# A change to a kernel

A Trainium2 kernel in Tile. Each change is traced through the code before it is run; then its result is given, and at the end why.

## The inputs

From the reference program:

~~~python
D_MODEL = 1024
BATCH = 1
SEQ = 128
DEPTH = 1
DEC_BATCH = 1
DEC_SEQ = 1024
PAST_LEN = 128
GRID_W = 64
HEAD_DIM = 64
N_HEADS_A = 8
N_KV_A = 2
N_HEADS_B = 8
N_KV_B = 2
WIDTH_A = N_HEADS_A * HEAD_DIM
WIDTH_B = N_HEADS_B * HEAD_DIM
MIX_WIDTH = WIDTH_A + WIDTH_B
KV_W_A = N_KV_A * HEAD_DIM
KV_W_B = N_KV_B * HEAD_DIM
SPLIT_SIZES = (WIDTH_A, KV_W_A, KV_W_A, WIDTH_A, WIDTH_B, KV_W_B, KV_W_B, WIDTH_B)
SPLIT_IDX = tuple(int(v) for v in np.cumsum(SPLIT_SIZES)[:-1])
IN_WIDTH = int(sum(SPLIT_SIZES))
Q_BLOCK = 128
WINDOW = 128
ROPE_THETA = 10000.0
EPS = 1e-6
NEG_INF = -1e30
kernel_name = "hybrid_parallel_gqa_window_diffusion_step"
_drawn_inputs = setup_inputs
def setup_inputs(seed: int = 0) -> dict:
    key = jax.random.key(seed)
    ks = jax.random.split(key, 20)
    f32 = jnp.float32
    nrm = lambda k, shape, s: jax.random.normal(k, shape, f32) * s
    return {
        "x_prompt": nrm(ks[0], (BATCH, SEQ, D_MODEL), 1.0),
        "x_sample": nrm(ks[1], (DEC_BATCH, DEC_SEQ, D_MODEL), 1.0),
        "cache_k_a": nrm(ks[2], (DEC_BATCH, DEPTH, PAST_LEN, N_KV_A, HEAD_DIM), 1.0),
        "cache_v_a": nrm(ks[3], (DEC_BATCH, DEPTH, PAST_LEN, N_KV_A, HEAD_DIM), 1.0),
        "cache_k_b": nrm(ks[4], (DEC_BATCH, DEPTH, PAST_LEN, N_KV_B, HEAD_DIM), 1.0),
        "cache_v_b": nrm(ks[5], (DEC_BATCH, DEPTH, PAST_LEN, N_KV_B, HEAD_DIM), 1.0),
        "c": nrm(ks[6], (DEC_BATCH, D_MODEL), 1.0),
        "c_ctx": nrm(ks[7], (D_MODEL,), 1.0),
        "w_mod": nrm(ks[8], (DEPTH, D_MODEL, 3 * D_MODEL), 0.02),
        "b_mod": nrm(ks[9], (DEPTH, 3 * D_MODEL), 0.02),
        "norm_gain": 1.0 + nrm(ks[10], (DEPTH, D_MODEL), 0.02),
        "w_in": nrm(ks[11], (DEPTH, D_MODEL, IN_WIDTH), D_MODEL ** -0.5),
        "qn_a": 1.0 + nrm(ks[12], (DEPTH, HEAD_DIM), 0.02),
        "kn_a": 1.0 + nrm(ks[13], (DEPTH, HEAD_DIM), 0.02),
        "qn_b": 1.0 + nrm(ks[14], (DEPTH, HEAD_DIM), 0.02),
        "kn_b": 1.0 + nrm(ks[15], (DEPTH, HEAD_DIM), 0.02),
        "sink_b": nrm(ks[16], (DEPTH, N_HEADS_B), 0.5),
        "w_out": nrm(ks[17], (DEPTH, MIX_WIDTH, D_MODEL), MIX_WIDTH ** -0.5),
    }
def setup_inputs(seed=0):
    import zlib
    import numpy as np
    out = dict(_drawn_inputs(seed))
    spreads = {}
    factors = {'cache_k_a': 8.0,
     'cache_v_a': 8.0,
     'cache_k_b': 7.668,
     'cache_v_b': 6.31,
     'norm_gain': 3.059,
     'qn_a': 8.0,
     'kn_a': 2.791,
     'qn_b': 8.0,
     'kn_b': 3.039,
     'sink_b': 8.0}
    for name, (base, spread) in spreads.items():
        noise = np.random.default_rng([zlib.crc32(name.encode()), seed]).standard_normal(out[name].shape)
        drawn = base * np.exp(spread * noise) if base else spread * noise
        out[name] = __import__('jax').numpy.asarray(drawn.astype(out[name].dtype))
    for name, factor in factors.items():
        out[name] = (out[name] * factor).astype(out[name].dtype)
    return out
~~~

## The kernel

This version passes the check below. Parts that the changes do not touch are left out, as marked.

~~~python
from contextlib import ExitStack
import numpy as np
import concourse.bass as bass
import concourse.tile as tile
from concourse import mybir
from concourse._compat import with_exitstack
F32 = mybir.dt.float32
F32R = mybir.dt.float32r
BF16 = mybir.dt.bfloat16
AF = mybir.ActivationFunctionType
ALU = mybir.AluOpType
AX = mybir.AxisListType
PSUM = bass.MemoryType.PSUM
DRAM = bass.MemoryType.DRAM
P = 128
D = 1024
KT = D // P
HD = 64
NT = 9
TOK = NT * P
NL = 8
GRID_W = 64
THETA = 10000.0
EPS = 1e-6
NEG = -1e30
CQ = {0: 0, 1: 1280}
CG = {0: 768, 1: 2048}
CKV = {0: 512, 1: 1792}
WRAW = 3
PROMPT_AT = 32
KS = (0, 1, 4, 5, 2, 3, 6, 7)
PL_DVE = (4,)
LAG = 3
LEAD = 4
EARLY = (0, 2)
LOADED = 4
NAT_AT = (0, 1, 2, 3)
NAT_FIRST = (0, 1, 2, 3)
MX_AT = (-4, -3, -2, -2, -1, 4, 5, 5, 7, 7, 8, 8)
MX_FIRST = (0, 1, 2, 2, 3, 4, 4, 5, 6, 6, 7, 8)
PH_DVE = 0
MX_END = 10
SPLIT_LAG = 2
WO_LATE = {12: 10, 13: 11, 11: 21, 14: 22, 15: 23}
LATE_RATE = 4
LATE_AT = (6, 7, 8, 9)
WO_STEPS = ((0, 4, 4), (1, 5, 5), (2, 6), (3, 7), (4, 8, 6), (5, 9), (6, 11), (7, 12, 10), (8, 13), (9, 14), (10, 16))
TURN = 2
PUT_LOW = 2
QUERY_AT = (0, 2, 3, 6)
PAD = 2
SECOND_FROM = 5
WARM = (8, 4)
LOADLEAD = 5
OUTRATE = 2.5
PADRATE = 3
POOL_LO = ("gb",)
NOG = 5
PES = 3
GATE_LATE = 2
END_AT = (1, 4, 6, 9)
PROMPT_END = (2, 4, 5, 7)
QTS = 5
PROMPT_LEAD = 4
EX_AT = (2, 2, 5)
ROWS_AT = (1, 1, 4, 6)
KV_ORDER = [0] + list(range(1, NT))
GATE_AT = (3, 7)
QUERY_LAST = (0, 1, 2, 4)
CACHE_AT = 8
VC_AT = 6
ONES_AT = 14
KEY_AT = (1, 3, 4)
KEY_TURN = 3
KEYS = 3
AHEAD = 3
THIRDS = [(0, 512), (512, 768), (768, TOK)]
GROUP = (1, 2, 4)
def place(t):
    return (t - 1) % NT
def in_order(tc, engines=None):
    last = {}
    for ins in tc.nc.cur_bb.bb.instructions:
        e = ins.engine
        if engines is not None and e not in engines:
            continue
        if e in last:
            tc.add_manual_dep(ins, last[e].name,
                              mybir.DependencyInfo(mybir.DependencyClass.NoSync, mybir.DependencyReason.DATA),
                              reason="in_order")
        last[e] = ins
@with_exitstack
def hybrid_step(ctx, tc, x_prompt, x_sample, cache_k_a, cache_v_a, cache_k_b, cache_v_b,
                cols, w_mod_ss, w_mod_g, b_mod, w_in, qn_a, kn_a, qn_b, kn_b, sink_b, w_out,
                k_ident, k_cos, k_sin, k_mask,
                y_prompt, y_sample, new_k_a, new_v_a, new_k_b, new_v_b):
    nc = tc.nc
    x_tile = [x_prompt[0]] + [x_sample[0, P * i : P * i + P, :] for i in range(NL)]
    y_tile = [y_prompt[0]] + [y_sample[0, P * i : P * i + P, :] for i in range(NL)]
    w_in, w_out = w_in[0], w_out[0]
    dram = ctx.enter_context(tc.tile_pool(name="dram", bufs=1, space=DRAM))
    q_dram = [[dram.tile([P, 1024], F32, name=f"qd{t}_{m}") for m in range(2)] for t in range(NT)]
    g_dram = dram.tile([16 * HD, TOK], F32, name="gd")
    gate_row = dram.tile([2, D], F32, name="gate_row")
    r_dram = [dram.tile([4, P], F32, name=f"rd{i}") for i in range(2 * NL)]
    agenda = {}
    now = [0]
    def later(n, f):
        agenda.setdefault(now[0] + n, []).append(f)
    def tick():
        now[0] += 1
        for f in agenda.pop(now[0], ()):
            f()
    ps = ctx.enter_context(tc.tile_pool(name="ps", bufs=1, space=PSUM))
    BANKS = {"A": 2, "B": 2, "C": 2, "D": 1, "E": 1}
    turn = {"mm": 0, "tr": 0}
    mm_tags = ["BAAB"]
    def bank(tag, name):
        return ps.tile([P, 512], F32, tag=tag, name=name, bufs=BANKS[tag])
    def bank_mm(name):
        turn["mm"] += 1
        return bank(mm_tags[0][turn["mm"] % len(mm_tags[0])], name)
    def bank_tr(name):
        turn["tr"] += 1
        return bank("DE"[turn["tr"] % 2], name)
    cst = ctx.enter_context(tc.tile_pool(name="cst", bufs=1))
    ident_r = cst.tile([P, P], F32R, name="ident_r")
    ident_b = cst.tile([P, P], BF16, name="ident_b")
    few = ctx.enter_context(tc.tile_pool(name="few", bufs=1, side="right"))
    sink = few.tile([P, 8], F32, name="sink")
    nsink = few.tile([P, 8], F32, name="nsink")
    mhalf = few.tile([P, 8], F32, name="mhalf")
    nc.vector.memset(mhalf, -0.5)
    m_nat = [few.tile([P, 4], F32R, name=f"m_nat{i}") for i in range(2)]
    diag = few.tile([4, 4], F32, name="diag")
    few.tile([P, 8], F32, name="pad0")
    def rsqrt_mean(pool, ss, n, width, name):
        ms = pool.tile([P, width], F32, tag="ms", name=f"ms_{name}")
        nc.vector.tensor_scalar(ms, ss, 1.0 / n, EPS, op0=ALU.mult, op1=ALU.add)
        r = pool.tile([P, width], F32, tag="rs", name=f"rs_{name}")
        nc.gpsimd.tensor_tensor(r, ms, mhalf[:, :width], op=ALU.pow)
        return r
    p1 = ExitStack()
    hp = ctx.enter_context(tc.tile_pool(name="hT", bufs=1))
    h_tile = {}
    for i, (a, b) in enumerate(THIRDS):
        for lo in range(2):
            for c in range(0, KT, GROUP[i]):
                h_tile[lo, i, c] = hp.tile([P, GROUP[i], b - a], F32R, tag=f"h{lo}{i}{c}", name=f"h{lo}_{i}_{c}")
    def h_at(lo, i, k, to):
        c = k - k % GROUP[i]
        return h_tile[lo, i, c][:, k - c, to]
    def third(ts):
        for i, (a, b) in enumerate(THIRDS):
            if a <= ts.start and ts.stop <= b:
                return i, slice(ts.start - a, ts.stop - a)
    sm = p1.enter_context(tc.tile_pool(name="sm", bufs=1))
    gain4 = sm.tile([P, 4, HD], F32, name="gain4")
    gsw4 = sm.tile([P, 4, HD], F32, name="gsw4")
    a_mod = sm.tile([P, KT, 2], F32, name="a_mod")
    b_col = sm.tile([P, KT, 2], F32, name="b_col")
    silc = sm.tile([P, 16], F32, name="silc")
    sm.tile([P, 16], F32, name="pad1")
    wrp = p1.enter_context(tc.tile_pool(name="wr", bufs=WRAW))
    wp = p1.enter_context(tc.tile_pool(name="w", bufs=8))
    class Weights:
        def __init__(self, cols, tag):
            self.pools = [(wrp, WRAW)] * KT
            self.cols, self.tag, self.hi, self.lo, self.raw = cols, tag, [], [], []
        def load(self):
            k = len(self.raw)
            if k == KT:
                return
            pool, bufs = self.pools[k]
            raw = pool.tile([P, 512], F32, tag="raw", name=f"raw{self.tag}_{k}", bufs=bufs)
            o = 0
            for c0, n in self.cols:
                nc.sync.dma_start(raw[:, o : o + n], w_in[P * k : P * k + P, c0 : c0 + n])
                o += n
            self.raw.append(raw)
        def load_all(self):
            for _ in range(sum(n for _, n in set(self.pools))):
                self.load()
        def split(self, eng=None):
            k = len(self.hi)
            h = wp.tile([P, 512], F32R, tag="whi", name=f"whi{self.tag}_{k}")
            l = wp.tile([P, 512], F32R, tag="wlo", name=f"wlo{self.tag}_{k}")
            nc.scalar.copy(h, self.raw[k])
            eng = eng or (nc.gpsimd if self.tag in POOL_LO and k % 2 else nc.vector)
            eng.tensor_tensor(l, self.raw[k], h, op=ALU.subtract)
            self.hi.append(h)
            self.lo.append(l)
            self.load()
    W_QA = Weights([(CQ[0], 512)], "qa")
    W_QB = Weights([(CQ[1], 512)], "qb")
    W_GA = Weights([(CG[0], 512)], "ga")
    W_KV = Weights([(CKV[0], 256), (CKV[1], 256)], "kv")
    W_GB = Weights([(CG[1], 512)], "gb")
    def project(out, w, t, k):
        i, tok = third(slice(P * place(t), P * place(t) + P))
        nc.tensor.matmul(out, h_at(0, i, k, tok), w.hi[k], start=(k == 0), stop=False)
        nc.tensor.matmul(out, h_at(0, i, k, tok), w.lo[k], start=False, stop=False)
        nc.tensor.matmul(out, h_at(1, i, k, tok), w.hi[k], start=False, stop=(k == KT - 1))
    def gate_products(out, w, ch, ts, k, first=True, last=True, part=None):
        cs = slice(P * ch, P * ch + P)
        if part != 1:
            gate_high(out, w, cs, ts, k, first)
        if part != 0:
            i, to = third(ts)
            nc.tensor.matmul(out, w.hi[k][:, cs], h_at(1, i, k, to), start=False, stop=(k == KT - 1 and last))
    def gate_high(out, w, cs, ts, k, first):
        i, to = third(ts)
        nc.tensor.matmul(out, w.hi[k][:, cs], h_at(0, i, k, to), start=(k == 0 and first), stop=False)
        nc.tensor.matmul(out, w.lo[k][:, cs], h_at(0, i, k, to), start=False, stop=False)
    beside = [0.0, 0.0, []]
    def block(out, mm, nxt, end):
        for half in range(2):
            tick()
            for k in range(4 * half, 4 * half + 4):
                mm(k)
                if end and k >= SPLIT_LAG:
                    nxt.split()
                beside[0] += beside[1]
                while beside[0] >= 1.0 and beside[2]:
                    beside[0] -= 1.0
                    beside[2].pop(0)()
        if end:
            for k in range(SPLIT_LAG):
                nxt.split()
    sg_tile = []
    def put_gates(pg, m, ch, ts):
        n = ts.stop - ts.start
        sg = sg_tile[-1](f"sg{m}_{ch}_{ts.start}")[:, 0:n]
        nc.scalar.activation(sg, pg, AF.Silu)
        r0 = 512 * m + P * ch
        (nc.scalar, nc.sync)[m].dma_start(g_dram[r0 : r0 + P, ts], sg)
    def put_pair(pg, ch):
        sg = sg_tile[-1](f"sgp{ch}")
        nc.scalar.activation(sg, pg, AF.Silu)
        nc.scalar.dma_start(g_dram[P * ch : P * ch + 2 * P, 512:768].rearrange("(c p) n -> p c n", p=P),
                            sg.rearrange("p (c n) -> p c n", c=2))
    def gates(w, m, nxt, thirds):
        pieces = [(ch, slice(a, b)) for a, b in thirds for ch in range(4)]
        for ch, ts in pieces:
            pg = bank_mm(f"pg{m}_{ch}_{ts.start}")[:, 0 : ts.stop - ts.start]
            block(pg, lambda k: gate_products(pg, w, ch, ts, k), nxt, nxt and (ch, ts) == pieces[-1])
            later(1, lambda pg=pg, ch=ch, ts=ts: put_gates(pg, m, ch, ts))
            yield
    FIRST = [1, 2, 3, 4, 5, 6]
    with tc.tile_pool(name="st", bufs=2, side="right") as st:
        ident = st.tile([P, P], F32, name="ident", bufs=1)
# ... lines 252 to 255 left out
        colt = st.tile([P, 48], F32, name="colt", bufs=1)
        nc.sync.dma_start(colt, cols)
        st.tile([P, 16], F32, name="pad3", bufs=1)
        wm = []
        def load_wm(j):
            w = st.tile([P, KT, 2, P], F32, tag="wm", name=f"wm{j}", bufs=3)
            for ks in (slice(0, 4), slice(4, 8)) if j == 0 else (slice(0, 8),):
                nc.sync.dma_start(w[:, ks], w_mod_ss[j][:, ks])
            wm.append(w)
        nc.scalar.activation(silc, colt[:, 0:16], AF.Silu)
        bsc1 = st.tile([P, 8], F32, name="bsc1", bufs=1)
        st.tile([P, 24], F32, name="pad4", bufs=1)
        nc.vector.tensor_scalar(bsc1, colt[:, 32:40], 1.0, None, op0=ALU.add)
        sil2 = silc.rearrange("p (c k) -> p k c", c=2)
        sil32 = st.tile([P, KT, 32], F32, name="sil32", bufs=1)
# ... lines 271 to 273 left out
        def modulate_rows(j):
            pm = pmod[j] = bank_tr(f"pm{j}")
            for k in range(KT):
                a = 32 * (k % 4)
                nc.tensor.matmul(pm[a : a + 32, 0:256], sil32[:, k, :], wm[j][:, k].rearrange("p s n -> p (s n)"),
                                 start=(k < 4), stop=(k >= 4), tile_position=(0, a))
            mrows[j] = st.tile([P, 256], F32, tag="mrows", name=f"mrows{j}")
            (nc.scalar.copy if j > 1 else nc.vector.tensor_copy)(mrows[j], pm[:, 0:256])
        def modulate(j):
            pm = pmod.pop(j)[:, 256:512]
            for s in range(2):
                cs = slice(P * s, P * s + P)
                nc.tensor.transpose(pm[:, cs], mrows[j][:, cs], ident)
            m4 = st.tile([P, 2, 2], F32, tag="m4", name=f"m4_{j}")
            nc.vector.tensor_reduce(m4, pm.rearrange("p (s g c) -> p s c g", s=2, c=32)[:, :, 0:2, :], axis=AX.X,
                                    op=ALU.add)
            nc.vector.tensor_scalar(a_mod[:, j, :], m4[:, 0], bsc1[:, j : j + 1], colt[:, 16 + j : 17 + j],
                                    op0=ALU.add, op1=ALU.mult)
            nc.vector.tensor_scalar(b_col[:, j, :], m4[:, 1], colt[:, 24 + j : 25 + j], None, op0=ALU.add)
        xn, rx, px = {}, {}, {}
        xT = st.tile([P, KT, TOK], F32, name="xT", bufs=1)
        def load_x(t):
            xn[t] = st.tile([P, D], F32, tag="xn", name=f"xn{t}", bufs=4)
            nc.sync.dma_start(xn[t], x_tile[t])
        def squares(t):
            sq = st.tile([P, D], BF16, tag="sq", name=f"sq{t}", bufs=1)
            ss = st.tile([P, 1], F32, tag="ss", name=f"ss{t}")
            nc.scalar.activation(sq, xn[t], AF.Square, accum_out=ss)
            ms = st.tile([P, 1], F32, tag="ms", name=f"msx{t}")
            nc.gpsimd.tensor_scalar(ms, ss, 1.0 / D, EPS, op0=ALU.mult, op1=ALU.add)
            rx[t] = st.tile([P, 1], F32, tag="rs", name=f"rsx{t}", bufs=4)
            nc.gpsimd.tensor_tensor(rx[t], ms, mhalf[:, 0:1], op=ALU.pow)
        def scaled(t):
            nc.vector.tensor_scalar(xn[t], xn[t], rx.pop(t), None, op0=ALU.mult)
        def turned_tile(t, tags, between=None):
            for c in range(2):
                if c and between:
                    between()
                px[t, c] = bank(tags[c], f"px{t}_{c}")
                for i in range(4):
                    k = 4 * c + i
                    nc.tensor.transpose(px[t, c][:, P * i : P * i + P], xn[t][:, P * k : P * k + P], ident)
        def keep(t, c, copy):
            at = slice(P * place(t), P * place(t) + P)
            copy(xT[:, 4 * c : 4 * c + 4, at], px.pop((t, c)).rearrange("p (k n) -> p k n", n=P))
        def modulated(j, t0, n, cond):
            w = P * n
            dst = slice(P * place(t0), P * place(t0) + w)
            i, to = third(dst)
            a, b = (x[:, j, cond : cond + 1] for x in (a_mod, b_col))
            hf = st.tile([P, 512], F32, tag="hf", name=f"hf{j}_{t0}", bufs=3)
            nc.scalar.activation(h_at(0, i, j, to), xT[:, j, dst], AF.Identity, scale=a, bias=b)
            nc.vector.tensor_scalar(hf[:, :w], xT[:, j, dst], a, b, op0=ALU.mult, op1=ALU.add)
            nc.gpsimd.tensor_tensor(h_at(1, i, j, to), hf[:, :w], h_at(0, i, j, to), op=ALU.subtract)
# ... lines 328 to 339 left out
        def warm(n):
            idle = bank("D", "idle")
            for _ in range(n):
                nc.tensor.matmul(idle, ident_b, ident_b.unsqueeze(1).to_broadcast([P, 4, P]), start=True, stop=True)
        second = [x for k in range(KT) for x in ((k, 7, 2, 0), (k, 0, 1, 1))]
        def first_gates(ch, k, part=None):
            gate_products(big[ch], W_GA, ch, slice(0, 512), k, part=part)
        def next_gates(ch, k):
            o = 256 * (ch % 2)
            gate_products(small[ch // 2][:, o : o + 256], W_GA, ch, slice(512, 768), k, ch % 2 == 0, ch % 2 == 1)
        def more():
            if second:
                modulated(*second.pop(0))
# ... lines 353 to 374 left out
        warm(WARM[1])
        big = [bank("AABB"[ch], f"pg0_{ch}_f") for ch in range(4)]
        sg_tile.append(lambda n: st.tile([P, 512], F32, tag="sg", name=n))
        rest = {3: 7, 4: 8, 5: 0}
        for j in range(1, KT + 2):
# ... lines 380 to 387 left out
            if j == 2:
                turned_tile(6, "CC")
                for c in range(2):
                    keep(6, c, copies[c])
                small = [bank("C", f"pg0_{ch}_s") for ch in (0, 2)]
                for k in range(2):
                    modulated(k, 5, 2, 0)
# ... lines 395 to 418 left out
            if j == 1:
                turned_tile(5, "DE")
                for c in range(2):
                    keep(5, c, copies[c])
            if j in rest:
                turned_tile(rest[j], "DE")
                for c in range(2):
                    keep(rest[j], c, copies[c])
# ... lines 427 to 433 left out
            if KT - 2 <= j < KT:
                raw = st.tile([P, KT, 2, P], F32, tag="wm", name=f"raw_qa{j}", bufs=3).rearrange(
# ... lines 436 to 446 left out
        for _ in gates(W_GA, 0, W_QA, THIRDS[2:]):
# ... lines 448 to 460 left out
    def rope_products(pool, qn, nh, tab_c, tab_s, t, name, bufs=2):
        cb = tab_c[:, t - 1, :].unsqueeze(1).to_broadcast([P, nh, HD])
        ra = pool.tile([P, nh, HD], F32, tag="ra", name=f"ra_{name}", bufs=bufs)
        nc.vector.tensor_tensor(ra, qn, cb, op=ALU.mult)
        rb = pool.tile([P, nh, HD], F32, tag="rb", name=f"rb_{name}", bufs=bufs)
        rv = rb.rearrange("p h (b s f) -> p h b s f", s=2, f=16)
        qv = qn.rearrange("p h (b s f) -> p h b s f", s=2, f=16)
        sv = tab_s[:, t - 1, :].rearrange("p (b s f) -> p b s f", s=2, f=16)
        for s in range(2):
            nc.vector.tensor_tensor(rv[:, :, :, s, :], qv[:, :, :, 1 - s, :],
                                    sv[:, :, s, :].unsqueeze(1).to_broadcast([P, nh, 2, 16]), op=ALU.mult)
        return ra, rb
    def rope_tables(pool, which, wait):
        out = []
        for n, src, g in (("tcos", k_cos, gain4), ("tsin", k_sin, gsw4)):
            tab = pool.tile([P, NL, HD], F32, name=f"{n}{which}", bufs=1)
            nc.sync.dma_start(tab, src)
            later(wait, lambda tab=tab, g=g: nc.vector.tensor_tensor(
                tab, tab, g[:, which, :].unsqueeze(1).to_broadcast([P, NL, HD]), op=ALU.mult))
            out.append(tab)
        return out
    with tc.tile_pool(name="qt", bufs=2, side="right") as qt:
        for w in (W_QB, W_KV):
            w.pools = [(qt, KT)] * KT
        sil32 = qt.tile([P, KT, 32], F32, name="sil32g", bufs=1)
# ... lines 486 to 488 left out
        def gate_sum(n, pg):
            for a in range(0, P, 32):
                nc.vector.tensor_tensor(bg[n], pg[a : a + 2], bg[n], op=ALU.add)
            nc.sync.dma_start(gate_row[:, 512 * n : 512 * n + 512], bg[n])
        def gate_rows(n):
            pg = bank_mm(f"pgate{n}")
            for k in range(KT):
                a = 32 * (k % 4)
                nc.tensor.matmul(pg[a : a + 32], sil32[:, k, :], wg[2 * n + k // 4][:, k % 4, :],
                                 start=(k < 4), stop=(k >= 4), tile_position=(0, a))
            later(1, lambda: gate_sum(n, pg))
        def load_wg(i):
            n, b = divmod(i, 2)
            wg.append(qt.tile([P, 4, 512], F32, tag="wg", name=f"wg{i}"))
            nc.sync.dma_start(wg[i], w_mod_g[512 * b : 512 * b + 512, 512 * n : 512 * n + 512].rearrange(
                "(k p) n -> p k n", p=P))
        def query(pq, m, t, tabs, n=1):
# ... lines 506 to 508 left out
            def squares():
                sq = qt.tile([P, 8, HD], F32, tag="sq", name=f"sq{nm}")
                nc.scalar.activation(sq, pqv, AF.Square)
                ss = qt.tile([P, 8], F32, tag="ss", name=f"ss{nm}")
                nc.vector.tensor_reduce(ss, sq, axis=AX.X, op=ALU.add)
                v["r"] = rsqrt_mean(qt, ss, HD, 8, nm)
            def scale():
                qn = qt.tile([P, 8, HD], F32, tag="qn", name=f"qn{nm}")
                nc.vector.tensor_tensor(qn, pqv, v["r"].unsqueeze(2).to_broadcast([P, 8, HD]), op=ALU.mult)
                v["qn"] = qn
                if t:
                    v["rot"] = rope_products(qt, qn, 8, *tabs[m], t, nm)
            def rotated():
                qf = qt.tile([P, 4, 2, HD], F32, tag="qf", name=f"qf{nm}", bufs=3)
                out = qf.rearrange("p h g d -> p g h d")
                pair = lambda a: a.rearrange("p (g h) d -> p g h d", g=2)
                if t:
                    nc.vector.tensor_tensor(out, *(pair(a) for a in v["rot"]), op=ALU.add)
                else:
                    nc.vector.tensor_tensor(
                        out, pair(v["qn"]), gain4[:, 2 * m, :].unsqueeze(1).unsqueeze(1).to_broadcast([P, 2, 4, HD]),
                        op=ALU.mult)
                v["qf"] = qf
            def turned():
                ptq = bank_tr(f"pt{nm}")
                for h in range(4):
                    nc.tensor.transpose(ptq[:, P * h : P * h + P], v["qf"][:, h].rearrange("p g d -> p (g d)"),
                                        ident_r.bitcast(F32))
                qo = [qt.tile([P, 512], F32R, tag=f"qo{i}", name=f"qo{i}{nm}") for i in range(2)]
                nc.scalar.copy(qo[0], ptq)
                put(qo[0], 0)
                later(1, lambda: low(ptq, qo))
            def low(ptq, qo):
                nc.vector.tensor_tensor(qo[1], ptq, qo[0], op=ALU.subtract)
                later(PUT_LOW, lambda: put(qo[1], 1))
            def put(part, i):
                for g in range(2):
                    nc.scalar.dma_start(q_dram[t][m][64 * i : 64 * i + 64, 512 * g : 512 * g + 512],
                                       part[64 * g : 64 * g + 64].bitcast(F32))
# ... lines 548 to 550 left out
        for m in range(2):
            w, nxt = ((W_QA, W_QB), (W_QB, W_KV))[m]
            ts = list(range(1, NT)) + [0]
            for t in ts:
# ... lines 555 to 557 left out
                if (m, t) in ((0, ts[-2]), (1, ts[GATE_AT[0]])):
# ... lines 559 to 561 left out
                    if n == 0:
                        bgt = qt.tile([34, 512], F32, name="bg", bufs=1)
# ... lines 564 to 572 left out
        vc = wrp.tile([P, 512], F32, tag="raw", name="vc")[:, 0:256].rearrange("p (m g d) -> p m g d", m=2, g=2)
# ... lines 574 to 583 left out
    kv = ctx.enter_context(tc.tile_pool(name="kv", bufs=1, side="right"))
    kha = kv.tile([P, 2, 9, P], F32R, name="kha")
    kla = kv.tile([68, 2, 9, P], F32R, name="kla")
    khb = kv.tile([P, 2, 12, P], F32R, name="khb")
    klb = kv.tile([P, 2, 12, P], F32R, name="klb")
    khp = kv.tile([P, 4, P], F32R, name="khp")
    klp = kv.tile([P, 4, P], F32R, name="klp")
    v_hi = kv.tile([P, 2, 20, 2, HD], F32R, name="v_hi")
    v_lo = kv.tile([P, 20, HD], F32R, name="v_lo")
    POS = [0, 2, 3, 5, 6, 8, 9, 11]
    def window(t):
        return (0 if t == 1 else POS[t - 2]), (12 if t == NL else POS[t] + 1)
    def split_values(src, j):
        nc.vector.tensor_tensor(v_lo[:, j : j + 2, :], src[:, 0], v_hi[:, 0, j : j + 2, 0, :], op=ALU.subtract)
        nc.vector.tensor_tensor(v_hi[:, 1, j : j + 2, 1, :], src[:, 1], v_hi[:, 1, j : j + 2, 0, :], op=ALU.subtract)
    with tc.tile_pool(name="kt", bufs=2) as kt:
        W_GB.pools[WRAW : WRAW + 2] = [(kt, 2)] * 2
        sg_tile.append(lambda n: kt.tile([P, 512], F32, tag="kh", name=n, bufs=KEYS))
# ... lines 602 to 609 left out
        for n, src in (("kcos", k_cos), ("ksin", k_sin)):
            tabs.append(kt.tile([P, NL, HD], F32, name=n, bufs=1))
            nc.sync.dma_start(tabs[-1], src)
        def two(a):
            return a.unsqueeze(2).to_broadcast([P, 4, 2, HD])
        def put_keys(k2, blk, idx, nm, n):
            def turned():
# ... lines 617 to 624 left out
                else:
# ... lines 626 to 632 left out
                    else:
                        at = POS[blk - 1]
                        nc.scalar.copy(khb[:, :, at, :], p4[:, 2:4])
                        low.append((klb[:, :, at, :], p4[:, 2:4], khb[:, :, at, :]))
                later(1, lambda: [nc.vector.tensor_tensor(*a, op=ALU.subtract) for a in low])
            later(n + KEY_TURN, turned)
        def put_values(src, t):
            j = 2 * t if t else 18
            nc.scalar.copy(v_hi[:, :, j : j + 2, 0, :], src)
            later(1, lambda: split_values(src, j))
        def key(pk, t, idx):
# ... lines 644 to 646 left out
            def squares():
                sq = kt.tile([P, 2, 2, HD], F32, tag="sq", name=f"sq{nm}", bufs=1)
                nc.scalar.activation(sq, pkv[:, :, 0], AF.Square)
                ss = kt.tile([P, 4], F32, tag="ss", name=f"ss{nm}")
                nc.vector.tensor_reduce(ss, sq.rearrange("p m g d -> p (m g) d"), axis=AX.X, op=ALU.add)
                v["r"] = rsqrt_mean(kt, ss, HD, 4, nm)
                put_values(pkv[:, :, 1], t)
                if t == 0:
                    vn = kt.tile([P, 4, HD], F32, name="vn", bufs=1).rearrange("p (m g) d -> p m g d", m=2)
                    nc.scalar.copy(vn, pkv[:, :, 1])
                    for m in range(2):
                        nc.sync.dma_start((new_v_a, new_v_b)[m][0, 0], vn[:, m])
            def scale():
                kn = kt.tile([P, 4, HD], F32, tag="kn", name=f"kn{nm}", bufs=1)
                for m in range(2):
                    for g in range(2):
                        i = 2 * m + g
                        nc.vector.scalar_tensor_tensor(kn[:, i], pkv[:, m, 0, g], v["r"][:, i : i + 1],
                                                       gain4[:, 2 * m + 1, :], op0=ALU.mult, op1=ALU.mult)
                v["kn"] = kn
                if t:
                    v["rot"] = rope_products(kt, kn, 4, *tabs, t, nm, 1)
            def final():
                k2 = kt.tile([P, 4, 2, HD], F32, tag="kh", name=f"k2{nm}", bufs=KEYS)
                if t:
                    nc.vector.tensor_tensor(k2, *(two(a) for a in v["rot"]), op=ALU.add)
                else:
                    nc.vector.tensor_copy(k2, two(v["kn"]))
                    for m in range(2):
                        nc.sync.dma_start((new_k_a, new_k_b)[m][0, 0], k2[:, 2 * m : 2 * m + 2, 0])
                put_keys(k2, t if t else -1, idx, nm, 0)
                tick_now()
            for d, f in zip(KEY_AT, (squares, scale, final)):
                later(d, f)
        def tick_now():
            for f in agenda.pop(now[0], ()):
                f()
        def cached():
            k2 = kt.tile([P, 4, 2, HD], F32, tag="kh", name="k2c", bufs=KEYS)
            nc.scalar.copy(k2, two(kc))
            put_keys(k2, 0, 0, "c", 0)
            tick_now()
# ... lines 689 to 702 left out
        later(1, lambda: sg_tile.append(lambda n: wrp.tile([P, 512], F32, tag="raw", name=n)))
        mm_tags[0] = "BC"
        for _ in range(4):
            next(gb)
    qs = ctx.enter_context(tc.tile_pool(name="qs", bufs=2, side="right"))
    qs.tile([P, 8], F32, name="pad2", bufs=1)
    qp = ctx.enter_context(tc.tile_pool(name="qp", bufs=2, side="right"))
    units = [(t, m, g) for t in range(1, NT) for g in range(2) for m in range(2)]
    units[PROMPT_AT:PROMPT_AT] = [(0, m, g) for g in range(2) for m in range(2)]
    NU = len(units)
# ... lines 713 to 715 left out
    def u_load(i):
        t, m, g = units[i]
        more = i % QTS > 3
        qt_ = (qp2[0] if more else qp).tile([P, 512], F32R, tag="qt", name=f"qt{i}", bufs=QTS - 4 if more else 4)
        nc.sync.dma_start(qt_.bitcast(F32), q_dram[t][m][:, 512 * g : 512 * g + 512])
        qtile[i] = qt_
    def max_items(i):
        t, m, g = units[i]
        out = []
        def item(h, b):
            if h == 0 and b == 0:
                mxtile[i] = qs.tile([P, 4, 3], F32, tag="mx", name=f"mx{i}", bufs=3)
            mx = mxtile[i]
            lhs = qtile[i][:, P * h : P * h + P]
            pm = bank("A", f"pmx{i}_{h}_{b}")
            if t == 0:
                for h in range(4):
                    hs = slice(P * h, P * h + P)
                    nc.tensor.matmul(pm[:, hs], qtile[i][:, hs], khp[:, g, :], start=True, stop=True)
                nc.vector.tensor_reduce(mx[:, :, 0], pm.rearrange("p (h n) -> p h n", h=4), axis=AX.X, op=ALU.max)
            else:
                nc.tensor.matmul(pm[:, 0:384], lhs, kha[:, g, 3 * b : 3 * b + 3, :], start=True, stop=True)
                nc.vector.tensor_reduce(mx[:, h, b : b + 1], pm[:, 0:384], axis=AX.X, op=ALU.max)
        def finish():
            qb_ = qp.tile([68, 512], F32R, tag="qb", name=f"qb{i}", bufs=2)
            nc.sync.dma_start(qb_[0:64, :].bitcast(F32), q_dram[t][m][0:64, 512 * g : 512 * g + 512])
            qbtile[i] = qb_
            mx = mxtile.pop(i)
            mn = m_nat[i // 2 % 2]
            if t > 0:
                m4 = qs.tile([P, 4], F32, tag="m4", name=f"m4{i}", bufs=3)
                nc.vector.tensor_reduce(m4, mx, axis=AX.X, op=ALU.max)
            else:
                m4 = mx[:, :, 0]
            nc.vector.tensor_scalar(mn, m4, -1.0, None, op0=ALU.mult)
            later(TURN, transpose)
        def transpose():
            pt = bank("A", f"ptm{i}")
            nc.tensor.transpose(pt[0:4, 0:P].bitcast(F32R), m_nat[i // 2 % 2], ident_r)
            nc.vector.tensor_tensor(qbtile[i][64:68, :].rearrange("p (h n) -> p h n", h=4),
                                    pt[0:4, 0:P].unsqueeze(1).to_broadcast([4, 4, P]),
                                    diag.unsqueeze(2).to_broadcast([4, 4, P]), op=ALU.mult)
        for h in range(4 if t else 1):
            for b in range(3 if t > 0 else 1):
                out.append(lambda h=h, b=b: item(h, b))
        return out, finish
    def weight_items(i):
        t, m, g = units[i]
        v = {}
        def small(name):
            return qs.tile([P, 4], F32, tag=name, name=f"{name}{i}")
        def first(n):
            if t:
                penat[i] = qp2[0].tile([P, 4, 512], F32, tag="pen", name=f"pen{i}")[:, :, 0:n]
            else:
                penat[i] = w3.tile([P, 512], F32, tag="pe", name=f"pen{i}", bufs=PES).rearrange(
                    "p (h n) -> p h n", h=4)
            for x in ("nm", "sum", "ex", "inv"):
                v[x] = small(x)
        def exp(h, s, scale):
            nc.scalar.activation(penat[i][:, h], s, AF.Exp, bias=v["nm"][:, h : h + 1], scale=scale,
                                 accum_out=v["sum"][:, h : h + 1])
        def item(h):
# ... lines 779 to 782 left out
            lhs = qtile[i][:, P * h : P * h + P]
            s = bank("A", f"sn{i}_{h}")[:, 0:n]
            nc.tensor.matmul(s, lhs, khb[:, g, p0:p1_, :], start=True, stop=False)
            nc.tensor.matmul(s, lhs, klb[:, g, p0:p1_, :], start=False, stop=True)
# ... lines 787 to 790 left out
        def prompt():
            first(P)
            s = bank("A", f"sn{i}")
            for h in range(4):
                hs = slice(P * h, P * h + P)
                nc.tensor.matmul(s[:, hs], qtile[i][:, hs], khp[:, 2 + g, :], start=True, stop=False)
                nc.tensor.matmul(s[:, hs], qtile[i][:, hs], klp[:, 2 + g, :], start=False, stop=True)
            mx = small("mx4")
            nc.vector.tensor_reduce(mx, s.rearrange("p (h n) -> p h n", h=4), axis=AX.X, op=ALU.max)
            nc.vector.scalar_tensor_tensor(v["nm"], mx, -1.0, nsink[:, 4 * g : 4 * g + 4], op0=ALU.mult, op1=ALU.min)
            for h in range(4):
                exp(h, s[:, P * h : P * h + P], 1.0)
        def finish():
            nc.gpsimd.tensor_tensor(v["ex"], v["nm"], sink[:, 4 * g : 4 * g + 4], op=ALU.add)
            if t:
                later(EX_AT[0], sinks)
                later(EX_AT[1], total)
                later(EX_AT[2], divide)
            else:
                sinks()
                later(1, total)
                later(1, divide)
        def sinks():
            nc.scalar.activation(v["ex"], v["ex"], AF.Exp)
        def total():
            nc.gpsimd.tensor_tensor(v["sum"], v["sum"], v["ex"], op=ALU.add)
        def divide():
            nc.vector.reciprocal(v["inv"], v["sum"])
            if t == 0:
                for h in range(4):
                    nc.vector.tensor_scalar(penat[i][:, h], penat[i][:, h], v["inv"][:, h : h + 1], None, op0=ALU.mult)
                return
            later(ROWS_AT[0], turned)
            later(ROWS_AT[1], put)
            later(ROWS_AT[2], rows)
            later(ROWS_AT[3], lambda: nc.gpsimd.tensor_tensor(sgl[i], sgl[i], v["rows"], op=ALU.mult))
        def turned():
            v["pt"] = bank("A", f"pti{i}")[0:4, 0:P]
            nc.tensor.transpose(v["pt"], v["inv"], ident_r.bitcast(F32))
        def put():
            iv = spare[0:4, 512 : 512 + P]
            nc.scalar.copy(iv, v["pt"])
            nc.sync.dma_start(r_dram[i // 2], iv)
        def rows():
            v["rows"] = spare[:, 512:768].rearrange("p (c n) -> p c n", c=2)
            for s in range(2):
                nc.sync.dma_start(v["rows"][HD * s : HD * s + HD],
                                  r_dram[i // 2].rearrange("(c s) n -> s c n", s=2)[s : s + 1].to_broadcast([HD, 2, P]))
        return ([lambda h=h: item(h) for h in range(4)] if t else [prompt]), finish
    wo_raw, wo_parts, wo_big = {}, {}, {}
    STAGE = {0: (1, 0, 7), 1: (0, 0, 7), 2: (1, 0, 6), 3: (0, 0, 6), 4: (1, 0, 7), 5: (0, 0, 7), 6: (1, 0, 7),
             7: (0, 1, 6), 8: (1, 1, 6), 9: (1, 1, 4), 10: (0, 1, 6)}
    def h_slot(lo, i, c, name):
        t = hp.tile([P, GROUP[i], THIRDS[i][1] - THIRDS[i][0]], F32R, tag=f"h{lo}{i}{c}", name=name)
        return t.rearrange("p k n -> p (k n)")
    def load_wo(i, pool=None):
        n, k = divmod(i, KT)
        if i in STAGE:
            wo_raw[i] = h_slot(*STAGE[i], f"wraw{i}").bitcast(F32)
        else:
            wo_raw[i] = pool.tile([P, 512], F32, tag="yt", name=f"wraw{i}")
        nc.sync.dma_start(wo_raw[i], w_out[P * k : P * k + P, 512 * n : 512 * n + 512])
    def wo_place(lo, i):
        if i < 8:
            return h_slot(lo, 0, i, f"wo{lo}_{i}")
        if i < 12:
            return h_slot(lo, 1, 2 * (i - 8), f"wo{lo}_{i}")
        a, o = divmod(4 * lo + i - 12, 3)
        if a not in wo_big:
            wo_big[a] = h_slot(a // 2, 2, 4 * (a % 2), f"wo_big{a}")
        return wo_big[a][:, 512 * o : 512 * o + 512]
    def split_wo(i):
        raw = wo_raw.pop(i)
        hi, lo = (wo_place(j, i) for j in range(2))
        wo_parts[i] = hi, lo
        nc.vector.tensor_copy(hi, raw)
        (nc.gpsimd if i % 2 else nc.vector).tensor_tensor(lo, raw, hi, op=ALU.subtract)
    mask = qp.tile([P, 512], BF16, name="mask", bufs=1)
    mask32 = wrp.tile([P, 512], F32, tag="raw", name="mask32")
# ... lines 870 to 873 left out
    for i in EARLY:
        items, end = max_items(i)
        beside[2] += items + [end]
    beside[:2] = 0.0, (len(beside[2]) + 0.5) / 56
    def wo_step(i, *then):
        split_wo(i)
        for j in then:
            load_wo(j)
    for i in range(4):
        load_wo(i)
    for i, at, *then in WO_STEPS:
        later(at, lambda i=i, then=then: wo_step(i, *then))
    ogp = ctx.enter_context(tc.tile_pool(name="ogp", bufs=NOG, side="right"))
    kept = {}
    def keep(k):
        for lo, src in enumerate((W_GB.hi[k], W_GB.lo[k])):
            if k % 2 == 0:
                kept[lo, k // 2] = ogp.tile([P, 2, P], F32R, tag=("ogh", "ogl")[lo], name=f"kept{lo}_{k}")
            nc.scalar.copy(kept[lo, k // 2][:, k % 2], src[:, 384:512])
# ... lines 893 to 906 left out
    qp2.append(ctx.enter_context(tc.tile_pool(name="qp2", bufs=1, side="right")))
    w3 = ctx.enter_context(tc.tile_pool(name="w3", bufs=4, side="right"))
    spare, gate = None, None
    def open_spare():
        nonlocal spare, gate
        spare = h_slot(1, 2, 4, "spare").bitcast(F32)
        wo_big[2] = h_slot(1, 2, 0, "wo_big2")
        gate = spare[:, 0:512], wo_big[2].bitcast(F32)[:, 1024:1536]
        for n in range(2):
            nc.sync.dma_start(gate[n], gate_row[0:1, 512 * n : 512 * n + 512].to_broadcast([P, 512]))
    late_gate = []
    def late_product(w, x, k, n):
        if n == 8:
            open_spare()
        if n == 0:
            late_gate.append(bank("D", "pgl")[:, 0:384])
        nc.tensor.matmul(late_gate[0], kept[w, k // 2][:, k % 2], h_at(x, 2, k, slice(0, 384)), start=n == 0, stop=n == 23)
        if n == 23:
            for a, b, tag in ((0, 256, "ogh"), (256, 384, "ogl")):
                late_gate.append((a, b, ogp.tile([P, 2, P], F32, tag=tag, name=f"sg{tag}").rearrange("p c n -> p (c n)")))
    def late_exp():
        for a, b, sg in late_gate[1:]:
            nc.scalar.activation(sg[:, 0 : b - a], late_gate[0][:, a:b], AF.Exp, scale=-1.0)
    def late_quotient(n):
        a, b, sg = late_gate[1 + n // 2]
        o = P * (n % 2)
        nc.vector.tensor_scalar(sg[:, o : o + P], sg[:, o : o + P], 1.0, None, op0=ALU.add)
        nc.vector.reciprocal(sg[:, o : o + P], sg[:, o : o + P])
        nc.vector.tensor_tensor(sg[:, o : o + P], late_gate[0][:, a + o : a + o + P], sg[:, o : o + P], op=ALU.mult)
        if a + o + P == b:
            nc.sync.dma_start(g_dram[512 + 3 * P : 512 + 4 * P, 768 + a : 768 + b], sg[:, 0 : b - a])
    lateq = [(0, 1, k) for k in (4, 5, 6, 7, 0, 1, 2, 3)] + [(w, 0, k) for k in range(KT) for w in range(2)]
    lateq = [lambda n=n, a=a: late_product(*a, n) for n, a in enumerate(lateq)]
    w2 = ctx.enter_context(tc.tile_pool(name="w2", bufs=2, side="right"))
    def blocks(t, m, g):
        if t == 0:
            k = (khp[:, g, :], klp[0:68, g, :]) if m == 0 else 0
            return [(k, v_hi[:, m, 18 + g], v_lo[:, 18 + g, :])]
        if m == 0:
            return [((kha[:, g, b, :], kla[:, g, b, :]), v_hi[:, 0, 2 * b + g], v_lo[:, 2 * b + g, :]) for b in range(9)]
        p0, p1_ = window(t)
        at = {p: b + 1 for b, p in enumerate(POS)}
        return [(p - p0, v_hi[:, 1, 2 * at.get(p, 0) + g], None) for p in range(p0, p1_)]
    pvb, og = {}, {}
    nsl = [0]
    outq, held = [], [0]
    def load_gate(i):
        if i < NU:
            t, m, g = units[i]
            sgl[i] = w2.tile([P, 2, P], F32, tag="sgl", name=f"sgl{i}")
            h0 = HD * (8 * m + 4 * g)
            nc.sync.dma_start(
                sgl[i], g_dram[h0 : h0 + 4 * HD, P * place(t) : P * place(t) + P].rearrange("(c p) n -> p c n", p=P))
    def parts_tiles(i, b):
        return [w3.tile([P, 512], F32R, tag=n, name=f"{n}{i}_{b}") for n in ("ph", "pl")]
    def scores(i, b, blk):
        t, m, g = units[i]
        s = bank("B", f"st{i}_{b}")
        ph, pl = parts_tiles(i, b)
        if m == 1:
            o = P * blk[0]
            for h in range(4):
                nc.tensor.transpose(s[:, P * h : P * h + P], penat[i][:, h, o : o + P], ident_r.bitcast(F32))
            nc.scalar.copy(ph, s)
            later(1, lambda: nc.vector.tensor_tensor(pl, s, ph, op=ALU.subtract))
            return ph, pl
        kh, kl = blk[0]
        nc.tensor.matmul(s, kh, qtile[i], start=True, stop=False)
        nc.tensor.matmul(s, kl, qbtile[i], start=False, stop=True)
        pe = w3.tile([P, 512], F32, tag="pe", name=f"pe{i}_{b}", bufs=PES)
        nc.scalar.activation(pe, s, AF.Exp)
        if i == 0 and b < PH_DVE:
            nc.vector.tensor_copy(ph, pe)
        else:
            nc.scalar.copy(ph, pe)
        if b in PL_DVE:
            later(1, lambda: nc.vector.tensor_tensor(pl, pe, ph, op=ALU.subtract))
        else:
            nc.gpsimd.tensor_tensor(pl, pe, ph, op=ALU.subtract)
        return ph, pl
    def values(i, b, last, blk, ph, pl):
        t, m, g = units[i]
        _, vh, vl = blk
        if b == 0:
            pvb[i] = bank("C", f"pv{i}")
        pv = pvb[i]
        two = vh.rearrange("p s d -> p (s d)")
        nc.tensor.matmul(pv, two, ph, start=(b == 0), stop=False)
        if m == 0:
            nc.tensor.matmul(pv[0:64, :], vl, ph, start=False, stop=False)
        nc.tensor.matmul(pv, two, pl, start=False, stop=last)
        if not last:
            return
        v = {}
        def inverse():
            v["rs"] = w2.tile([64, 512], F32, tag="rs", name=f"rs{i}", bufs=1)
            if m == 1:
                nc.scalar.copy(v["rs"], pv[64:128, :])
                return
            nc.scalar.activation(v["rs"], pv[64:128, :], AF.Ln)
            nc.scalar.activation(v["rs"], v["rs"], AF.Exp, scale=-1.0)
        def gated():
            rs = v["rs"]
            o = 768 + 256 * (i % 3)
            of = spare[:, o : o + 256].rearrange("p (c n) -> p c n", c=2)
            pvv = pv[0:64, :].rearrange("p (c s n) -> p c s n", s=2, n=P)
            srv = rs.rearrange("p (c s n) -> p c s n", s=2, n=P)
            for s in range(2):
                nc.vector.tensor_tensor(of[64 * s : 64 * s + 64], pvv[:, :, s, :], srv[:, :, s, :],
                                        op=ALU.add if m else ALU.mult)
            nc.gpsimd.tensor_tensor(of, of, sgl.pop(i), op=ALU.mult)
            later(GATE_LATE, lambda: load_gate(i + 2))
            v["of"] = of
        def parts():
            while held[0] == NOG:
                outq.pop(0)()
            held[0] += 1
            oh = ogp.tile([P, 2, P], F32R, tag="ogh", name=f"ogh{i}")
            ol = ogp.tile([P, 2, P], F32R, tag="ogl", name=f"ogl{i}")
            nc.scalar.copy(oh, v["of"])
            og[t, 2 * m + g] = oh, ol
            later(1, lambda: nc.gpsimd.tensor_tensor(ol, v["of"], oh, op=ALU.subtract))
        ends = END_AT if t else PROMPT_END
        for n, f in zip(ends, (inverse, gated, parts)):
            later(n, f)
        if m == 1:
            later(ends[3], lambda: outq.extend(out_items(t, g)))
    po, yt, gt = {}, {}, {}
    def load_sum(t, n):
        hs = slice(512 * n, 512 * n + 512)
        yt[n] = w2.tile([P, 512], F32, tag="yt", name=f"yt{t}_{n}")
        nc.sync.dma_start(yt[n], x_tile[t][:, hs])
        gt[n] = gate[n]
        if t == 0:
            gt[n] = w3.tile([P, 512], F32, tag="pe", name=f"gt{n}", bufs=PES)
            nc.sync.dma_start(gt[n], gate_row[1:2, hs].to_broadcast([P, 512]))
    def out_items(t, g):
        last = t == units[-1][0]
        def mm(n, k, p):
            if k == KS[0] and p == 0:
                po[n] = bank("DE"[n], f"po{t}_{n}")
            if n == 0 and k == KS[4] and p == 0:
                for j in range(2):
                    load_sum(t, j)
            oh, ol = (a[:, k % 2, :] for a in og[t, k // 2])
            a, lo = ((oh, 0), (oh, 1), (ol, 0))[p]
            nc.tensor.matmul(po[n], a, wo_parts[KT * n + k][lo], start=(k == KS[0] and p == 0),
                             stop=(k == KS[-1] and p == 2))
            if n == 1 and k % 2 == 1 and p == 2:
                held[0] -= 1
            if k == KS[-1] and p == 2:
                for q in (slice(0, 256), slice(256, 512)) if last and n else (slice(0, 512),):
                    nc.vector.tensor_tensor(po[n][:, q], po[n][:, q], gt[n][:, q], op=ALU.mult)
                    nc.vector.tensor_tensor(yt[n][:, q], po[n][:, q], yt[n][:, q], op=ALU.add)
                    nc.sync.dma_start(y_tile[t][:, 512 * n + q.start : 512 * n + q.stop], yt[n][:, q])
        ks = KS[4 * g : 4 * g + 4]
        return [lambda n=n, k=k, p=p: mm(n, k, p)
                for kk in ((ks[:2], ks[2:]) if last else (ks,)) for n in range(2) for k in kk for p in range(3)]
    slots, start = [], []
    for i in range(NU):
        start.append(len(slots))
        bl = blocks(*units[i])
        slots += [(i, b, b == len(bl) - 1, blk) for b, blk in enumerate(bl)]
        slots += [None] * (PAD - len(bl))
    due = {}
    def put(s, f):
        due.setdefault(s, []).append(f)
    for i, (t, m, g) in enumerate(units):
        if i in EARLY:
            continue
        if m == 0:
            items, done = max_items(i)
            at, end = [start[i - 2] + a for a in (MX_AT if i > 2 else MX_FIRST)], start[i - 2] + MX_END
            if t == 0:
                end = start[i] - LEAD
                at = [end - 1]
        else:
            items, done = weight_items(i)
            at = [start[i - 1] + j for j in (NAT_AT if i > 1 else NAT_FIRST)] if t else [start[i] - PROMPT_LEAD]
            end = at[-1] + 1
        if i >= LOADED:
            first = max(start[i - QTS + 1] - 1, at[0] - LOADLEAD, 0)
            assert first < at[0] or first == 0, (i, first, at)
            put(first, lambda i=i: u_load(i))
        for s, f in zip(at, items):
            put(s, f)
        put(end, done)
    credit, live, late = 0.0, [], 0.0
    load_gate(0)
    load_gate(1)
    for s in range(len(slots) + LAG + PROMPT_END[3]):
        tick()
        if s < len(slots):
            live.append((slots[s], slots[s] and scores(slots[s][0], slots[s][1], slots[s][3])))
        for n, at in WO_LATE.items():
            if s == at:
                load_wo(n, w2)
                later(3, lambda n=n: split_wo(n))
        if s in LATE_AT:
            n = LATE_AT.index(s)
            late_quotient(n - 1) if n else late_exp()
        for f in due.get(s, ()):
            f()
        rate = OUTRATE if s < len(slots) and slots[s] else PADRATE
        credit = min(credit + rate, 6.0) if outq else 0.0
        while outq and credit >= 1.0:
            outq.pop(0)()
            credit -= 1.0
        late += LATE_RATE
        while lateq and late >= 1.0:
            lateq.pop(0)()
            late -= 1.0
        if s >= LAG and live:
            slot, parts = live.pop(0)
            if slot:
                values(*slot, *parts)
    for f in outq:
        f()
    in_order(tc)
def _consts():
    f = np.float32
    inv = (f(THETA) ** (-np.arange(16, dtype=f) / f(16))).astype(f)
    tok = np.arange(NL * P)
    row = (tok // GRID_W).astype(f)
    col = (tok % GRID_W).astype(f)
    ar, ac = row[:, None] * inv[None, :], col[:, None] * inv[None, :]
    ang = np.concatenate([ar, ar, ac, ac], axis=-1).astype(np.float64)
    sign = np.concatenate([-np.ones(16), np.ones(16)] * 2)
    lay = lambda a: np.ascontiguousarray(a.astype(f).reshape(NL, P, HD).transpose(1, 0, 2))
# ... lines 1136 to 1146 left out
def _layout(c, c_ctx, norm_gain, b_mod, w_mod):
    cols = np.concatenate([a.reshape(-1, P) for a in (c, c_ctx, norm_gain, b_mod)]).T
    w = w_mod[0].reshape(KT, P, 3, KT, P)
    ss = np.stack([w[:, :, 1], w[:, :, 0]], axis=2).transpose(3, 1, 0, 2, 4)
    return {"cols": cols, "w_mod_ss": ss, "w_mod_g": w_mod[0][:, 2 * D :]}
_INS = ["x_prompt", "x_sample", "cache_k_a", "cache_v_a", "cache_k_b", "cache_v_b", "cols", "w_mod_ss", "w_mod_g",
        "b_mod", "w_in", "qn_a", "kn_a", "qn_b", "kn_b", "sink_b", "w_out"]
_OUTS = [((1, 128, 1024), "float32"), ((1, 1024, 1024), "float32")] + [((1, 1, 128, 2, 64), "float32")] * 4
def kernel(**inputs):
# ... lines 1156 to 1165 left out
    for name, a in given.items():
        a = _np.ascontiguousarray(a)
        arrays[f"in_{name}_dram"] = a
        args.append(nc.dram_tensor(f"in_{name}_dram", a.shape, _mybir.dt.from_np(a.dtype), kind="ExternalInput").ap())
    for i, (shape, dtype) in enumerate(_OUTS):
        dt = _mybir.dt.from_np(_np.dtype(dtype))
        args.append(nc.dram_tensor(f"out_{i}_dram", shape, dt, kind="ExternalOutput").ap())
# ... lines 1173 to 1177 left out
~~~

## The check

Each version is built for the chip and then run in the instruction-level simulator with its race detector on. The run must end, and the outputs must be finite and agree with the reference within bounds. A version can fail by a data race, a semaphore race, a deadlock, NaN or inf, wrong values, a read of memory that it has not written, or a refusal by the build. The simulator fills memory that was never written with NaN and refuses most reads of bytes that still belong to an earlier tile. Tile gives a tile its slot at its first write; tiles of one tag take their slots in the order in which the code first writes them, while other ready work may be reordered; a deadlock over slots is found when the kernel is built. The race detector takes semaphore waits and drains, with what follows from them, as order. Queue order serves between TensorE's matmuls and transposes, except in the row-tile case below; on another engine it does not order a compute instruction's write after an earlier compute instruction's read, whatever the distance. It also counts as data races, when nothing orders them, two engines on one PSUM bank and 32-partition quadrant, reads included; two matmuls from different row tiles of one tiling mode into one bank and quadrant; and two Pool instructions in which different Q7 cores both read or both write the same 16 partitions, the cores being counted from each operand's start partition. A wait on an engine's compute instruction covers its earlier compute instructions. Most reads of SBUF or PSUM bytes last written under another tensor's name are refused, padding included.

## Change 1, to the kernel above

~~~diff
--- before.py
+++ after.py
@@ -39,11 +39,11 @@
 MX_AT = (-4, -3, -2, -2, -1, 4, 5, 5, 7, 7, 8, 8)
 MX_FIRST = (0, 1, 2, 2, 3, 4, 4, 5, 6, 6, 7, 8)
 PH_DVE = 0
-MX_END = 10
+MX_LEAD = 3
 SPLIT_LAG = 2
-WO_LATE = {12: 10, 13: 11, 11: 21, 14: 22, 15: 23}
-LATE_RATE = 4
-LATE_AT = (6, 7, 8, 9)
+WO_LATE = {12: 10, 13: 11, 11: 27, 14: 29, 15: 31}
+LATE_RATE = 8
+LATE_AT = (3, 4, 5, 6)
 WO_STEPS = ((0, 4, 4), (1, 5, 5), (2, 6), (3, 7), (4, 8, 6), (5, 9), (6, 11), (7, 12, 10), (8, 13), (9, 14), (10, 16))
 TURN = 2
 PUT_LOW = 2
@@ -62,6 +62,7 @@
 PROMPT_END = (2, 4, 5, 7)
 QTS = 5
 PROMPT_LEAD = 4
+VALUES_A = (33, 35)
 EX_AT = (2, 2, 5)
 ROWS_AT = (1, 1, 4, 6)
 KV_ORDER = [0] + list(range(1, NT))
@@ -988,7 +989,7 @@
         t, m, g = units[i]
         _, vh, vl = blk
         if b == 0:
-            pvb[i] = bank("C", f"pv{i}")
+            pvb[i] = bank("A" if i in VALUES_A else "C", f"pv{i}")
         pv = pvb[i]
         two = vh.rearrange("p s d -> p (s d)")
         nc.tensor.matmul(pv, two, ph, start=(b == 0), stop=False)
@@ -1044,7 +1045,7 @@
         last = t == units[-1][0]
         def mm(n, k, p):
             if k == KS[0] and p == 0:
-                po[n] = bank("DE"[n], f"po{t}_{n}")
+                po[n] = bank(("DB" if last else "DE")[n], f"po{t}_{n}")
             if n == 0 and k == KS[4] and p == 0:
                 for j in range(2):
                     load_sum(t, j)
@@ -1076,7 +1077,7 @@
             continue
         if m == 0:
             items, done = max_items(i)
-            at, end = [start[i - 2] + a for a in (MX_AT if i > 2 else MX_FIRST)], start[i - 2] + MX_END
+            at, end = [start[i - 2] + a for a in (MX_AT if i > 2 else MX_FIRST)], start[i] - MX_LEAD
             if t == 0:
                 end = start[i] - LEAD
                 at = [end - 1]
~~~

### Trace

1. The diff, hunk by hunk.
 - Constants: `MX_END = 10` becomes `MX_LEAD = 3`; `WO_LATE` moves the loads of 11, 14, 15 from slots 21, 22, 23 to 27, 29, 31 (tag `yt`); `LATE_RATE` 4→8 and `LATE_AT` (3,4,5,6) touch bank D, tags `ogh`/`ogl`, `spare` and `wo_big2`.
 - `VALUES_A = (33, 35)` is added.
 - `values`: `pv` of units 33 and 35 goes on tag A (2 banks), not C.
 - `out_items`: the last tile's second accumulator uses tag B, not E.
 - Schedule: the end of a max unit becomes `start[i] - MX_LEAD` (`qb`, `m_nat`, a bank A transpose).

2. Slot numbers. An m=0 unit of t>0 has 9 blocks. `window` gives 3 blocks for t=1, 4 for t=2..7, and 3 for t=8. Hence start = 0, 9, 12, 21, 24, 33, 37 and so on. `PROMPT_AT = 32` puts the prompt after all 32 sample units, so units 32..35 are t=0 and `last` is true for t=0. With S = start[32], one block plus one pad each gives starts S, S+2, S+4, S+6 and a slot list ending at S+8.

3. `MX_LEAD`. Units 0 and 2 are in `EARLY` and skipped. Unit 4: the new end is 24-3 = 21, the old one 12+10 = 22. Unit 6: 37-3 = 34, as before (24+10). Unit 30: start[28]+12-3 = start[28]+9, one earlier than before. Is every max item issued first? `MX_AT` ends at 8, giving slot 20 for unit 4 and start[28]+8 for unit 30. `mxtile.pop(i)` therefore finds a full tile with all 12 entries written.

4. Does the transpose come before the scores? `later(TURN, transpose)` runs at start[i]-3+2 = start[i]-1, and `scores` reads `qbtile[i]` from start[i]. Rows 0..63 come from the DMA in `finish`, rows 64..67 from the multiply in `transpose`, both under the name `qb{i}`. The `qb` tag has two buffers: unit 4 takes unit 0's, last read at slot 8. `m_nat[0]` was last transposed for unit 0, and unit 30 uses `m_nat[1]`, last used by unit 26. Both reuses are tracked by Tile.

5. Could the earlier transpose disturb bank A's order? At slot 22 unit 3 runs `turned` and `put`: items at 12..15, finish at 16, divide at 21, then one more. Unit 4's transpose is at 23. Each A tile is written and read before the next is issued, apart from lines of `item` left out that the change does not alter. No tile on A is held across slots here.

6. `LATE_RATE = 8`. `late` reaches 8 each slot, so products n=0..7 go at s=0, 8..15 at s=1, 16..23 at s=2. `late_exp` is at s=3 and needs the two entries appended at n=23; the append happened at s=2. The quotients n=0,1,2 at s=4,5,6 select tile 1, 1, 2 with o = 0, 128, 0, which covers all 384 columns.

7. `open_spare` now runs at s=1, n=8. It takes tags h124 and h120. Which reads of the old h1 tiles remain? The list starts with (0,1,k) for k = 4..7, 0..3, exactly n=0..7. All later entries have x=0. So no `h_at(1, 2, ..)` follows the replacement, and the sync DMAs into the new tiles wait on products already issued. Those products need bank D, `kept` and the old h tiles, none of which depends on these DMAs, so no cycle forms.

8. h0 tiles: `split_wo(12)` at 10+3 = 13 first takes h020 and h024. The x=0 products end at s=2. `wo_big[2]` columns 1024..1535 hold the gate, while 14's and 15's low parts take offsets 0 and 512, which do not touch it.

9. Late gate tiles: `kept` uses four buffers of `ogh` and four of `ogl`, `NOG` is 5, so the sg tiles take the fifth. The first `parts` comes at 8+3+6 = 17, after all of them are finished. Bank D is read by ScalarE in `late_exp` and VectorE in `late_quotient`; the Trainium skill's PSUM page says even two engines' reads of one bank and quadrant collide. Both are accesses to one tensor, `pgl`, which Tile serializes by bank. Its next D tenant is `po` at 23 or later.

10. `WO_LATE`. Splits come three slots after loads: 11 at 30, 14 at 32, 15 at 34. First consumer: unit 1's out items arrive at 11+3+9 = 23 with k = 0,1,4,5, so parts 8, 9, 12, 13 for n=1; 12 and 13 were split at 13 and 14. Unit 3 has its last values at 23+3 = 26 and extends `outq` at 35, with 10, 11, 14, 15. 15 exists from 34: margin one slot. Can `parts` force a pop sooner? It pops only what is in `outq`, and the g=1 items are not there before 35.

11. Tag `yt`, two buffers: 11 loaded at 27 and read at 30; 14 loaded at 29 and read at 32; 15 at 31 reuses 11's, read at 30. `load_sum` for t=1 is in the g=1 items, at 35 or later, after 15's split at 34. Each wait points to an earlier instruction. The targets h016/h116 for 11 follow raw 10's and raw 8's staging there, now by more distance.

12. `VALUES_A`. Unit 33's first value matmul is at S+2+3 = S+5, unit 35's at S+9. Are other A tiles behind them? The last are the prompt weights of 35 at S+6-4 = S+2 and unit 34's transpose at end S plus 2 = S+2. None follows, so holding an A bank until `gated` (S+9, S+13) blocks nothing; two banks serve two tiles. m=1 has one block: `start=True` with `two, ph`, then `stop=last` with `two, pl`, writing all 128 partitions before `inverse` and `gated` read them. C then serves 32 and 34.

13. B for the last `po[1]`. Final scores on B are at S+6, with the subtraction at S+7. Unit 33's out items arrive at S+5+7 = S+12, after t=8's at S+2+9 = S+11, so `po[1]` is rebound only after every t=8 item in `outq`. Two B banks are idle by then. The g=1 items arrive at S+16; the loop runs to S+17 and the rest drains after it. The operands and the `start`/`stop` flags are unchanged, and `n=1` indexes "DB" validly.

14. Space: no SBUF tile is added and `BANKS` still totals 8. `MX_END` has no remaining use in printed lines.

15. Weighing. Every moved producer stays ahead of its consumer in code, and dependencies are Tile's. The riskiest access is the replacement of the h1 tiles at s=1; the order in `lateq`, all x=1 products first, closes it. Next is part 15 at 34 against items at 35. The remaining doubt is a slot interaction in lines left out. The forecast is a pass.

Verdict before the run: it passes the check (chance of passing: 90 in 100).

### Result

The version passed the check.

## Why change 1 passed

A near version deadlocked:

~~~text
DeadlockException: Deadlock detected!
Tile wraw15_4182 (needed by I-4183, InstDMACopy from kernel.py::853) is waiting for a slot of tag 'yt' of pool 'w2' (bufs=2); all of that tag's slots are held by yt1_0_4133, yt1_1_4135.
Tile pmx8_2_0_4304 (needed by I-4305, InstMatmult from kernel.py::738) is waiting for a slot of tag 'A' of pool 'ps' (bufs=2); all of that tag's slots are held by pmx8_1_2_4283, sn7_3_4257.
If the tiles on a line above must be live at the same time, raise bufs= for their tag or give some of them another tag.
  line 1174, in kernel: with _tile.TileContext(nc) as tc:
~~~

From that version to this one:

~~~diff
--- before.py
+++ after.py
@@ -42,5 +42,5 @@
 MX_LEAD = 3
 SPLIT_LAG = 2
-WO_LATE = {12: 20, 13: 22, 11: 33, 14: 35, 15: 37}
+WO_LATE = {12: 10, 13: 11, 11: 27, 14: 29, 15: 31}
 LATE_RATE = 8
 LATE_AT = (3, 4, 5, 6)
~~~

The tight place is tag `yt` of `w2`, with two slots shared by late weight loads and `load_sum`. Unit 3 starts at 21, so its last values are at 26 and its out items arrive at 35. Unit 1's 24 items, present from 23, are gone by then, so the first new item runs `load_sum` at 35. With `15: 31`, `load_wo(15)` comes at 31 and its split at 34, before both sum tiles.

In the near version `15: 37` puts that load after `load_sum`. The message shows it waiting while `yt1_0` and `yt1_1` hold both slots. `in_order(tc)` keeps each engine's instructions in code order. The stores `nc.sync.dma_start(y_tile[t]...` that must finish before either tile is released therefore stand behind the waiting weight load on the sync queue. That is the cycle. `yt1_1` also needs part 15 itself, through `wo_parts[KT * n + k]` at n=1, k=7.

The second line, `pmx8_2_0` on tag A, is likely a consequence. The near version's `split_wo(15)` at 40 stops VectorE, and the reduction of `pmx8_1_2` at 41 stands behind it.

The slot rule comes from the message and the stated check, the queue order from the code. The near version got no program, so nothing of it reaches a chip.

The trace in hindsight. Step 11 decided it: "after 15's split at 34" puts the last late `yt` tile ahead of `load_sum` at 35, and the recount agrees: 21+2+3+9 = 35 and 31+3 = 34. Step 10's one-slot margin is the same pair of numbers. The trace did not say what a load of part 15 after `load_sum` would do, namely the sync-queue cycle through the `y_tile` stores. Step 5 leaned on left-out lines of `item`; the pass settles that doubt for the build and the simulator. It settles likewise the bank moves of steps 12 and 13 and the early replacement of h1 tiles in step 7.

To carry over. When a late load shares a slot tag with tiles of another stream and each engine's order is fixed, count the slot at which each is first written. Check that the last load precedes the other stream's tiles whenever their release stands behind it on the same queue.
